# A change to a kernel

A Trainium2 kernel in Tile. Each change is traced through the code before it is run; then its result is given, and at the end why.

## The inputs

From the reference program:

~~~python
D_MODEL = 1024
BATCH = 1
SEQ = 512
DEPTH = 2
GRID_W = 64
CTX_LEN = 256
N_MIXERS = 2
N_ATTN_LAYERS = (DEPTH + N_MIXERS - 1) // N_MIXERS
N_RET_LAYERS = DEPTH // N_MIXERS
HEAD_DIM = 64
N_HEADS = D_MODEL // HEAD_DIM
N_KV_HEADS = N_HEADS // 4
GQA_GROUP = N_HEADS // N_KV_HEADS
WINDOW = 128
ATTN_BLOCK = 128
ATTN_PROJ = (N_HEADS + 2 * N_KV_HEADS) * HEAD_DIM
RET_HEADS = D_MODEL // 256
RET_QK_DIM = D_MODEL // RET_HEADS
RET_V_DIM = 2 * D_MODEL // RET_HEADS
RET_VWIDTH = 2 * D_MODEL
RET_CHUNK = 128
RET_PROJ = 2 * D_MODEL + 2 * RET_VWIDTH
D_FF = -(-8 * D_MODEL // (3 * 256)) * 256
ROPE_BASE = 10000.0
EPS = 1e-6
NEG_INF = -1e30
kernel_name = 'hybrid_swa_sink_retention_dit'
_drawn_inputs = setup_inputs
def setup_inputs(seed: int = 0) -> dict:
    key = jax.random.key(seed)
    ks = jax.random.split(key, 19)
    f32 = jnp.float32
    def nrm(k, shape, scale):
        return jax.random.normal(k, shape, f32) * scale
    gamma = 1.0 - 2.0 ** (-5.0 - np.arange(RET_HEADS))
    decay_init = jnp.asarray(np.log(gamma / (1.0 - gamma)), dtype=f32)
    return {
        'x': nrm(ks[0], (BATCH, SEQ, D_MODEL), 1.0),
        'c': nrm(ks[1], (BATCH, D_MODEL), 1.0),
        'ctx': nrm(ks[2], (BATCH, CTX_LEN, D_MODEL), 1.0),
        'c_ctx': nrm(ks[3], (D_MODEL,), 1.0),
        'ada_w': nrm(ks[4], (DEPTH, D_MODEL, 6 * D_MODEL), 0.5 * D_MODEL ** -0.5),
        'ada_b': nrm(ks[5], (DEPTH, 6 * D_MODEL), 0.02),
        'norm1_g': 1.0 + nrm(ks[6], (DEPTH, D_MODEL), 0.02),
        'norm2_g': 1.0 + nrm(ks[7], (DEPTH, D_MODEL), 0.02),
        'ffn_w_in': nrm(ks[8], (DEPTH, D_MODEL, 2 * D_FF), D_MODEL ** -0.5),
        'ffn_w_out': nrm(ks[9], (DEPTH, D_FF, D_MODEL), D_FF ** -0.5),
        'attn_w_qkv': nrm(ks[10], (N_ATTN_LAYERS, D_MODEL, ATTN_PROJ), D_MODEL ** -0.5),
        'attn_q_norm': 1.0 + nrm(ks[11], (N_ATTN_LAYERS, HEAD_DIM), 0.02),
        'attn_k_norm': 1.0 + nrm(ks[12], (N_ATTN_LAYERS, HEAD_DIM), 0.02),
        'attn_sink': nrm(ks[13], (N_ATTN_LAYERS, N_HEADS), 0.5),
        'attn_w_o': nrm(ks[14], (N_ATTN_LAYERS, N_HEADS * HEAD_DIM, D_MODEL), (N_HEADS * HEAD_DIM) ** -0.5),
        'ret_w_qkvg': nrm(ks[15], (N_RET_LAYERS, D_MODEL, RET_PROJ), D_MODEL ** -0.5),
        'ret_decay_logit': decay_init[None, None, :] + nrm(ks[16], (N_RET_LAYERS, 2, RET_HEADS), 0.01),
        'ret_gn_g': 1.0 + nrm(ks[17], (N_RET_LAYERS, RET_VWIDTH), 0.02),
        'ret_w_o': nrm(ks[18], (N_RET_LAYERS, RET_VWIDTH, D_MODEL), RET_VWIDTH ** -0.5),
    }
def setup_inputs(seed=0):
    import zlib
    import numpy as np
    out = dict(_drawn_inputs(seed))
    spreads = {}
    factors = {'norm1_g': 7.681,
     'norm2_g': 6.412,
     'attn_q_norm': 8.0,
     'attn_k_norm': 8.0,
     'attn_sink': 8.0,
     'ret_gn_g': 8.0}
    for name, (base, spread) in spreads.items():
        noise = np.random.default_rng([zlib.crc32(name.encode()), seed]).standard_normal(out[name].shape)
        drawn = base * np.exp(spread * noise) if base else spread * noise
        out[name] = jnp.asarray(drawn.astype(out[name].dtype))
    for name, factor in factors.items():
        out[name] = (out[name] * factor).astype(out[name].dtype)
    return out
~~~

## The kernel

This version passes the check below. Parts that the changes do not touch are left out, as marked.

~~~python
import math
from contextlib import ExitStack
import concourse.bass as bass
import concourse.tile as tile
from concourse import mybir
from concourse._compat import with_exitstack
F32 = mybir.dt.float32
F32R = mybir.dt.float32r
BF16 = mybir.dt.bfloat16
AF = mybir.ActivationFunctionType
ALU = mybir.AluOpType
P = 128
# ... lines 13 to 42 left out
def dit_kernel(ctx, tc, xT, cT, crow, small, consts, masks, tabs0, tabs1, jtab, adaQ, adaN, adaT, wst, out):
    nc = tc.nc
    mult, add, sub = ALU.mult, ALU.add, ALU.subtract
# ... lines 46 to 50 left out
    rp = ctx.enter_context(tc.tile_pool(name="rp", bufs=1, reuse_waits="tile"))
    psJ = ctx.enter_context(tc.tile_pool(name="psJ", bufs=1, reuse_waits="tile", space=PSUM))
    def T(pool, cols, tag, bufs, dt=F32):
        return pool.tile([P, cols], dt, tag=tag, bufs=bufs, name=tag)
    def pj(n=512):
# ... lines 56 to 75 left out
    def after(ins, others):
        for o in others:
            tc.add_manual_dep(ins.ins, o.ins.name, order, reason="table set turn")
# ... lines 79 to 83 left out
        ins = nc.scalar.activation(*args, **kw)
# ... lines 85 to 88 left out
        ins = nc.scalar.activation(out_, in_, AF.Silu)
# ... lines 90 to 96 left out
    def w_raw(pool=None, bufs=2):
        raw = T(pool or rp, 1024, "wraw", bufs)
        nc.sync.dma_start(raw, wst[wpos[0]])
        wpos[0] += 1
        return raw
    def w_parts(pool, own=2):
        bufs = own
# ... lines 104 to 109 left out
    def next_w(pool, own=2, raw=None, behind=(), low=()):
        raw = raw or w_raw()
        hi, lo = w_parts(pool, own)
        after(nc.scalar.copy(hi, raw), behind)
        after(nc.vector.tensor_tensor(lo, raw, hi, op=sub), low)
# ... lines 115 to 118 left out
        after(nc.tensor.matmul(o, whi, xhi, start=first, stop=False), behind)
# ... lines 120 to 125 left out
        for k in range(KT):
            for w, o in zip(ws, os):
                ins = mm3(o, (w[0][:, k * P:(k + 1) * P], w[1][:, k * P:(k + 1) * P]), hs[k], k == 0, k == KT - 1)
            if k == at and between:
                between([ins])
    def split(t, hi, lo):
        nc.scalar.copy(hi, t)
        return nc.vector.tensor_tensor(lo, t, hi, op=sub)
    def load_stream(s, first=0, end=KT):
        res = []
        if s == 0:
            for k in range(KT):
                t = T(rp, 512, "res", 12)
                nc.sync.dma_start(t, xT[:, k, :])
                res.append(t)
        else:
            for k in range(first, end, 2):
                t = T(rp, 512, "res", 12)
                nc.sync.dma_start(t.rearrange("p (a n) -> p a n", a=2), cT[:, k:k + 2, :])
                res += [t[:, 0:SC], t[:, SC:2 * SC]]
        return res
    def t_sq(n):
        return T(rp, 512, "sq", 2)[:, :n]
    def t_hn(n):
        return T(rp, 512, "hn", 2)[:, :n]
    def t_y(s):
        return T(rp, NTOK[s], f"y{s}", 1)
    def neg_half_rstd(y, z, tot, count):
        first = lnexp(y, tot, AF.Ln, scale=1.0 / count, bias=eps)
        lnexp(y, y, AF.Exp, scale=-0.5)
        square = nc.scalar.activation(z, y, AF.Square, scale=0.5 / math.sqrt(count))
        nc.vector.scalar_tensor_tensor(z, tot, count * EPS, z, add, mult)
        nc.vector.scalar_tensor_tensor(y, z, -0.75, y, add, mult)
        return first, square
    ssq = [None, None]
    def add_square(s, k, t, c=slice(None), eng=nc.vector, tmp=t_sq, fresh=True):
        if k == 0:
            if fresh:
                ssq[s] = t_y(s)
            return nc.scalar.activation(ssq[s][:, c], t[:, c], AF.Square)
        sq = tmp(NTOK[s])[:, c]
        ins = nc.scalar.activation(sq, t[:, c], AF.Square)
        eng.tensor_tensor(ssq[s][:, c], ssq[s][:, c], sq, op=add)
        return ins
    def rms(s, c=slice(None), bank=pj, behind=()):
        y = ssq[s][:, c]
        n = y.shape[1]
        tot = bank()[:, :n]
        after(nc.tensor.matmul(tot, ones, y, start=True, stop=True), behind)
        return neg_half_rstd(y, t_sq(n), tot, D)
    hpool = [None]
    def t_h(s):
        return T(hpool[0], 512, ("h", "hc")[s], (16, 8)[s], F32R)
    def off_grid(pool, cols):
        nc.gpsimd.memset(T(pool, cols, "off%d" % cols, 1), 0.0)
    def h_tiles(s):
        hi = t_h(s)
        if s == 0:
            return hi, t_h(s)
        return hi[:, 0:SC], hi[:, SC:2 * SC]
    def modulate(l, s, which, k, res, h, c=slice(None), t=None, behind=()):
        y = ssq[s][:, c]
        if t is None:
            t = t_hn(y.shape[1])
        after(nc.vector.scalar_tensor_tensor(t, res[k][:, c], acol[l, s, which][:, k:k + 1], y, mult, mult), behind)
        hi, lo = h[0][:, c], h[1][:, c]
        b = mods[l, s][:, 3 * which, k:k + 1]
        nc.scalar.activation(hi, t, AF.Identity, bias=b)
        return nc.vector.scalar_tensor_tensor(lo, t, b, hi, add, sub)
    def norm_mod(l, s, which, res):
        h = []
        for k in range(KT):
            h.append(h_tiles(s))
            last = modulate(l, s, which, k, res, h[k])
        return h, last
    def gated_add(s, l, part, d, o, res):
        return nc.vector.scalar_tensor_tensor(res[d], o, mods[l, s][:, part, d:d + 1], res[d], mult, add)
    def cond_rows(pool):
        cr = T(pool, 2048, "crow", 1)
        nc.sync.dma_start(cr, crow.broadcast_to([P, 2048]))
        for i in range(2):
            silu(cr[:, i * 1024:(i + 1) * 1024], cr[:, i * 1024:(i + 1) * 1024])
        return cr
    tiled = []
    def ada_tile(l, part, d, streams, cr, behind, room, w=None):
        j = part * 8 + d
        if w is None:
            w = T(room, 1024, "adaw", 1 if l else 3)
        (nc.gpsimd if l else nc.sync).dma_start(w, adaT[l, j])
        for s in streams:
            junk = T(rp, 1024, "y0", 1, BF16) if l else T(room, 1024, "junk", 1, BF16)
            tiled.append(nc.vector.tensor_tensor_reduce(junk, w, cr[:, s * 1024:(s + 1) * 1024], 1.0,
                                                 sm_t[:, C_ADAB + l * 48 + j:C_ADAB + l * 48 + j + 1], mult, add,
                                                        mods[l, s][:, part, d:d + 1]))
            after(tiled[-1], behind)
    A = ExitStack()
    psA = A.enter_context(tc.tile_pool(name="psA", bufs=1, reuse_waits="tile", space=PSUM))
    hpool[0] = A.enter_context(tc.tile_pool(name="hA", bufs=1, reuse_waits="tile", side="right"))
    pT = lambda: T(psA, 512, "pT", 2)
    pO = lambda: T(psA, 512, "pO", 1)
    def cond_columns(pool):
        t = T(pool, 256, "ccol", 1).rearrange("p (k c) -> p k c", c=32)
        nc.vector.memset(t, 0.0)
        silu(t[:, :, 0:2], sm_t[:, C_C:C_C + 16].rearrange("p (k s) -> p k s", s=2))
        return t
    ccol = cond_columns(hpool[0])
    ln_exp_turn()
    def unit_load(u):
        w = []
        for kk in range(4):
            w.append(T(st_p, 1024, "adan", 8))
            nc.sync.dma_start(w[kk], adaN[u, kk])
        return [t[:, a * 512:(a + 1) * 512] for t in w for a in range(2)]
    def ada_unit(u, w, bank=pT, ccol=ccol):
        part, d0 = u // 2, u % 2 * 4
        o = bank()[:, 0:P]
        for k in range(KT):
            for j in range(4):
                nc.tensor.matmul(o[32 * j:32 * j + 32, :], ccol[:, k, :], w[k][:, j * P:(j + 1) * P],
                                 start=k == 0, stop=k == KT - 1)
        rows = t_sq(P)
        nc.scalar.copy(rows, o)
        def finish():
            t = bank()[:, 0:P]
            nc.tensor.transpose(t, rows, ident)
            tv = t.rearrange("p (j c) -> p c j", c=32)
            for s in range(2):
                nc.vector.tensor_tensor(mods[0, s][:, part, d0:d0 + 4], tv[:, s, :],
                                        sm_t[:, C_ADAB + 4 * u:C_ADAB + 4 * u + 4], op=add)
        return finish
    def ada_quarter_load(q):
        w = [T(st_p, 1024, "adan", 8) for _ in range(4)]
        for i in (2, 3, 0, 1):
            nc.sync.dma_start(w[i], adaQ[q, i // 2, i % 2])
        return w
    def quarter_product(o, w, part):
        for k2 in range(4):
            for j in range(4):
                k = 2 * k2 + j // 2
                c0 = (k % 4) * 256 + j % 2 * P
                nc.tensor.matmul(o[32 * j:32 * j + 32, part * P:(part + 1) * P], ccol[:, k, :],
                                 w[2 * part + k // 4][:, c0:c0 + P], start=k2 == 0, stop=k2 == 3)
    def quarter_columns(q, t, s, parts=(0, 1)):
        tv = t.rearrange("p (f h d c) -> p c h f d", f=2, h=2, d=2)
        bias = sm_t[:, C_ADAB:C_ADAB + 16].rearrange("p (f d) -> p f d", f=2)[:, :, 2 * q:2 * q + 2]
        f = slice(parts[0], parts[-1] + 1)
        col = mods[0, s][:, f, 2 * q:2 * q + 2]
        nc.vector.tensor_tensor(col, tv[:, s, 0, f], bias[:, f], op=add)
        nc.vector.tensor_tensor(col, tv[:, s, 1, f], col, op=add)
        if 1 in parts:
            fold_gain(0, s, 0, 2 * q, 2 * q + 2)
    def ada_quarter(q, w, copy, scale_fill, shift_fill, middle=None):
        o, t = pT()[:, 0:256], pT()[:, 0:256]
        scales, shifts = (T(st_p, P, "rows", 2) for _ in range(2))
        quarter_product(o, w, 1)
        copy(scales, o[:, P:])
        scale_fill()
        nc.tensor.transpose(t[:, P:], scales, ident)
        quarter_columns(q, t, 0, (1,))
        if middle:
            middle()
        quarter_product(o, w, 0)
        nc.scalar.copy(shifts, o[:, 0:P])
        shift_fill()
        nc.tensor.transpose(t[:, 0:P], shifts, ident)
        return lambda: quarter_columns(q, t, 0, (0,)), lambda: quarter_columns(q, t, 1)
    AK = ExitStack()
    akv = AK.enter_context(tc.tile_pool(name="akv", bufs=1, reuse_waits="tile"))
    psS = ExitStack()
# ... lines 295 to 297 left out
    h, raw = [[], []], []
# ... lines 299 to 302 left out
    def raw_cols(i, c):
        return raw[i][:, c] if i < 2 else raw[i][c.start // 512][:, c.start % 512:c.start % 512 + c.stop - c.start]
# ... lines 305 to 308 left out
    def low(i, c):
# ... lines 310 to 313 left out
    raw = [T(rp, 1024, "wraw", 2) for _ in range(2)]
    raw += [key_room(), key_room()]
# ... lines 316 to 384 left out
    def values(s, q, tiles=None):
# ... lines 386 to 399 left out
    def key_room_w(raw=None, behind=()):
        if raw is None:
            raw = w_raw()
            raw = raw[:, 0:512], raw[:, 512:1024]
        hi, lo = [], []
        for c in range(2):
            hi.append(T(akv, 512, "k", 8, F32R))
            lo.append(T(akv, 512, "k", 8, F32R))
            after(nc.scalar.copy(hi[c], raw[c]), behind)
            nc.vector.tensor_tensor(lo[c], raw[c], hi[c], op=sub)
# ... lines 410 to 439 left out
    with tc.manual_schedule(engines={mybir.EngineType.PE, mybir.EngineType.DVE, mybir.EngineType.Activation}):
# ... lines 441 to 452 left out
        hidden0(0, 0, 1, between=(lambda: low(0, quarters[0]), lambda: low(1, quarters[0])), shifts=c0)
# ... lines 454 to 456 left out
        low(2, HEAD)
# ... lines 458 to 462 left out
        hidden0(0, 2, 3, between=(lambda: low(0, quarters[1]), lambda: low(1, quarters[1])), shifts=c0, at=1)
        c1()
        high(2, BACK)
        low(2, BACK)
# ... lines 467 to 469 left out
        low(0, quarters[2])
        low(1, quarters[2])
# ... lines 472 to 481 left out
        low(3, HEAD)
        keys(0, 2)
        hidden0(1, 0, 1)
        low(0, quarters[3])
        low(1, quarters[3])
# ... lines 487 to 497 left out
        low(3, BACK)
# ... lines 499 to 541 left out
    def make_q(j, w=None, raw=None, behind=()):
        w = w or cut(next_w(None, 0, raw, behind, behind))
# ... lines 544 to 711 left out
    for piece in make_q(1, raw=q_raw[1], behind=[key_last[1]]):
# ... lines 713 to 716 left out
    streams = []
    def load_streams():
        context = load_stream(1)
        streams.extend(((0, load_stream(0)), (1, context)))
# ... lines 721 to 739 left out
    def last_room_w():
        raw, lo = w_raw(), T(akv, 1024, "rope0", 1, F32R)
        hi = [T(akv, 512, "k", 8, F32R) for _ in range(2)]
        for c in range(2):
            cs = slice(512 * c, 512 * c + 512)
            after(nc.scalar.copy(hi[c], raw[:, cs]), copied[-1:])
            nc.vector.tensor_tensor(lo[:, cs], raw[:, cs], hi[c], op=sub)
        return [(hi[k // 4][:, k % 4 * P:k % 4 * P + P], lo[:, k * P:k * P + P]) for k in range(KT)]
    def out_part(s, d, k0, k1, bank=pj):
# ... lines 749 to 754 left out
        ins = gated_add(s, 0, 2, d, begun[s, d], streams[s][1])
        add_square(s, d, streams[s][1][d])
# ... lines 757 to 830 left out
    (_, xr), (_, cres) = streams
# ... lines 832 to 854 left out
    psF = F.enter_context(tc.tile_pool(name="psF", bufs=1, reuse_waits="tile", space=PSUM))
    Q = ExitStack()
    hq = Q.enter_context(tc.tile_pool(name="hq", bufs=1, reuse_waits="tile", side="right"))
    fp = F.enter_context(tc.tile_pool(name="fp", bufs=1, reuse_waits="tile"))
# ... lines 859 to 914 left out
        rounded[0] = nc.scalar.copy(a[:, c], t)
        return nc.vector.tensor_tensor(a[:, c.start + WIDE:c.stop + WIDE], t, a[:, c], op=sub)
    def project_half(w, i, tag):
        o = bank(tag)
        project(w, [A[k, i] for k in range(KT)], o)
        return o
    def gate_half(w, i):
        t = t_hn(384)
        silu(t, project_half(w, i, "X"))
        return t
    def plain(w, ts=()):
        a = new_act()
        ts = [*ts, *(gate_half(w[0], i) for i in range(len(ts), 2))]
        for i in range(2):
            finish_half(a, i, ts[i], project_half(w[1], i, "Y"))
        return a
    def first_two(w, w1):
        a, ts = new_act(), []
        for i in range(2):
            X, Y = bank("X"), bank("Y")
            project_pair(w, [A[k, i] for k in range(KT)], (X, Y), None if i else context_shape)
            t = t_sq(384)
            silu(t, X)
            finish_half(a, i, t, Y)
            if i == 0:
                ts.append(gate_half(w1[0], 0))
                w1.append(spare_w(context_scaled[3:4], context_scaled[3:4]))
        return a, plain(w1, ts)
    def raw_turn():
        raws[0] += 1
        return w_raw(None if raws[0] % 3 else fp, 2 if raws[0] % 3 else 1)
    def ada_next(behind):
        if ada_q and f >= ADA_FROM:
            ada_tile(*ada_q.pop(0), cr, [behind], fp)
    last_product, copies, rounded, copied_up = [None], [], [None], []
    def seven(middle=None):
        g, u = raw_turn(), raw_turn()
        l_, r_ = slice(0, 512), slice(512, 1024)
        b11 = w_parts(fp, 1)
        after(nc.scalar.copy(b11[0], g), copied_up if f == PLAIN + 1 else [])
        nc.vector.tensor_tensor(b11[1], g, b11[0], op=sub)
        t1 = T(fp, 512, "bhi", 1, F32R), T(fp, 512, "blo", 1, F32R)
        nc.vector.tensor_tensor(g[:, l_], u[:, l_], g[:, l_], op=sub)
        split(g[:, l_], *t1)
        nc.vector.tensor_tensor(g[:, l_], u[:, r_], g[:, l_], op=sub)
        nc.vector.tensor_tensor(g[:, r_], g[:, r_], g[:, l_], op=sub)
        b24 = w_parts(fp, 1)
        high = nc.scalar.copy(b24[0], g)
        half = nc.vector.tensor_tensor(b24[1], g, b24[0], op=sub)
        if middle:
            for ins in thirds:
                after(ins, [high])
            middle()
        nc.vector.tensor_tensor(u[:, l_], u[:, r_], u[:, l_], op=sub)
        b3 = w_parts(fp, 1)
        third = nc.scalar.copy(b3[0], u)
        nc.vector.tensor_tensor(b3[1], u, b3[0], op=sub)
        if cr:
            ada_next(half)
        X, Y, Z = bank("X"), bank("Y"), bank("Z")
        c11, c12, c22, c21 = t_hn(384), t_hn(384), t_sq(384), t_sq(384)
        a = new_act()
        product(Y, operand["11"], b11, 0, True)
        ins = [nc.scalar.copy(c11, Y)]
        after(rounded[0], ins)
        after(third, ins)
        product(X, operand["12"], b11, 512, True)
        nc.vector.tensor_tensor(c11, c11, X, op=add)
        silu(c11, c11)
        product(Y, operand[2], b24, 0, False)
        copies[:] = [nc.scalar.copy(c12, Y)]
        product(Z, operand[1], t1, 0, True)
        copies.append(nc.scalar.copy(c21, Z))
        product(Y, operand[3], b3, 0, False)
        copied_up[:] = [nc.scalar.copy(c22, Y)]
        nc.vector.tensor_tensor(c22, c22, c21, op=add)
        product(Z, operand[4], b3, 512, False)
        nc.vector.tensor_tensor(c12, c12, Z, op=add)
        finish_half(a, 0, c12, c11)
        last_product[0] = product(Y, operand["22"], b24, 512, False)
# ... lines 995 to 1004 stand in the diff
        for c in range(2):
            hi, lo = (T(ep, 768, "aq", 8, F32R)[:, 0:512] for _ in range(2))
            src = raw[:, 512 * c:512 * c + 512]
            after(nc.scalar.copy(hi, src), copies[:1])
            nc.vector.tensor_tensor(lo, src, hi, op=sub)
            w[0].append(hi)
            w[1].append(lo)
        copies.pop(0)
        return w
    def out_products(o, wd, c0, acts, c, step, behind=(), ks=None):
        gsz = len(acts)
        for k in ks or range(gsz):
            a, b = divmod(c0 + k * step, 512)
            ws = [x[a][:, b:b + P] if isinstance(x, list) else x[:, c0 + k * step:c0 + k * step + P] for x in wd]
            mm3(o, ws, (acts[k][:, c], acts[k][:, c.start + WIDE:c.stop + WIDE]), k == 0, k == gsz - 1,
                () if k else behind)
    def output(acts):
        nd = 1024 // (len(acts) * P)
        w = []
        for d in range(KT):
            if len(w) * nd <= d:
                w.append(next_w(fp, 1, raw_turn()))
            for s, res, c in streams:
                o = bank("Z")[:, 0:SC] if s else pj()
                out_products(o, w[d // nd], d % nd * P, acts, c, nd * P)
                ins = gated_add(s, 0, 5, d, o, res)
                if cr and s == 0 and d % 2:
                    ada_next(ins)
    def last_output(acts):
        w, added, begun = [], [], []
        def sum_up(s, d, o, res, part, fresh):
            added.append(nc.vector.scalar_tensor_tensor(res[d][:, part], o, mods[0, s][:, 5, d:d + 1],
                                                        res[d][:, part], mult, add))
            add_square(s, d, res[d], part, eng=nc.gpsimd if s else nc.vector, fresh=fresh)
        for s, res, c, part in ((0, xr, HALVES[0], HALVES[0]), (1, cres, slice(SX, WIDE), slice(0, SC)),
                                (0, xr, HALVES[1], HALVES[1])):
# ... lines 1041 to 1047 stand in the diff
                else:
                    begun.append(o)
                    out_products(o, w[0], d * P, acts, c, 2 * P, last_product, range(3))
                    if not d:
                        continue
                    for i, p in enumerate(begun):
                        out_products(p, w[0], i * P, acts, c, 2 * P, ks=(3,))
                    sum_up(s, 0, begun[0], res, part, True)
                    for ins in tiled[-2:]:
                        after(ins, added)
                sum_up(s, d, o, res, part, s == 1 or c.start == 0)
                if s and d == 2:
                    ln_exp_turn()
                    rms(0, HALVES[0], lambda: bank("X"))
                elif d == 2 and c.start and not s:
                    rms(1, bank=lambda: bank("Y"))
    def unit(u):
        w = [T(hq, 768, "aq", 20)[:, 0:512] for _ in range(KT - 4 * (u == 11))]
        if u == 11:
            more = T(fp, 2048, "crow", 1)
            w += [more[:, i * 512:(i + 1) * 512] for i in range(4)]
        for k in range(KT):
            nc.sync.dma_start(w[k], adaN[u, k // 2][:, k % 2 * 512:k % 2 * 512 + 512])
        return ada_unit(u, w, pj, columns)
    ada_q = []
    for i in range(2 * KT):
        ada_q += [(1, 2 + (2 * i + e) // KT, (2 * i + e) % KT, (0,)) for e in range(2)]
        ada_q.append((1, i // KT, i % KT, (0, 1)))
    wsel[0] = 0
    raws = [0]
    cr = None
    w01 = [next_w(fp, 1)]
    latent_shape(w01)
    first = first_two(w01, [next_w(fp, 1, low=shaped[-1])])
    columns = cond_columns(hq)
    ends = [unit(10), unit(11)]
    token_sums()
    f, prev = 0, None
    for gsz in FFN_GROUPS:
        acts = []
        for i in range(gsz):
            if f < PLAIN:
                acts.append(first[f])
                if f == 1:
                    ends.pop(0)()
            else:
                a, end = seven(last_sum if f == PLAIN else None)
                acts.append(a)
                if f == PLAIN:
                    ends.pop(0)()
                    cr = cond_rows(fp)
                if i or f == PLAIN + 2:
                    ada_next(end)
            if i == 0 and prev is not None:
                output(prev)
            f += 1
        prev = acts
    assert not ada_q
    Q.close()
    H = ExitStack()
    hpool[0] = H.enter_context(tc.tile_pool(name="hR", bufs=1, reuse_waits="tile", side="right"))
    wsel[0] = 2
    last_output(prev)
    F.close()
    E.close()
    for l, s, w in ((1, 0, 0), (1, 1, 0), (1, 0, 1)):
        fold_gain(l, s, w)
    wsel[0] = 0
    R = ExitStack()
    hS = H.enter_context(tc.tile_pool(name="hS", bufs=1, reuse_waits="tile", side="right"))
    psR = R.enter_context(tc.tile_pool(name="psR", bufs=1, reuse_waits="tile", space=PSUM))
    qw = R.enter_context(tc.tile_pool(name="qw", bufs=1, reuse_waits="tile"))
    qa = R.enter_context(tc.tile_pool(name="qa", bufs=1, reuse_waits="tile"))
    qp = R.enter_context(tc.tile_pool(name="qp", bufs=1, reuse_waits="tile"))
    W4 = lambda n: T(psR, 512, n, 2)
    h_sum = [(T(hS, 512, "sA", 16, F32R), T(hS, 512, "sA", 16, F32R)) for _ in range(KT)]
    h_first = [T(hpool[0], 512, "aq", 12, F32R) for _ in range(4)]
    h_rest = [(T(hpool[0], 512, "aq", 12, F32R), T(hpool[0], 512, "aq", 12, F32R)) for _ in range(4)]
    chunk_base = wpos[0]
    def chunk(i, own=False):
        raw = T(qw, 1024, "wx", 4) if own else T(rp, 1024, "wraw", 2)
        nc.sync.dma_start(raw, wst[i])
        return raw
    def split_chunk(raw, behind=(), low=()):
        hi, lo = w_parts(qp)
        after(nc.scalar.copy(hi, raw), behind)
        last_split[0] = nc.vector.tensor_tensor(lo, raw, hi, op=sub)
        after(last_split[0], low)
        return hi, lo
    last_split, hm = [None], []
    def t_qk(dt=F32R):
        return T(hpool[0], 512, "qk", 8, dt)
    def operands(first, sums):
        def of(n):
            if isinstance(n, int):
                return lambda k: [a[:, HALVES[n % 2 if n < 3 else n == 3]] for a in sums[2 * k + (n in (2, 3))]]
            return lambda k: first(4 * (n[1] == "2") + k, int(n[0]) - 1)
        return of
    def token_sums(hm, part, sh2, sums, behind=()):
        q1, q2 = HALVES
        shift = mods[1, 0][:, part]
        nc.vector.tensor_tensor(sh2[:, 0:4], shift[:, 0:4], shift[:, 4:8], op=add)
        for k in range(4):
            t1, t2 = hm[k], hm[k + 4]
            after(nc.vector.scalar_tensor_tensor(t2[:, q2], t1[:, q2], sh2[:, k:k + 1], t2[:, q2], add, add), behind)
            nc.vector.tensor_tensor(t1[:, q2], t1[:, q1], t1[:, q2], op=sub)
            nc.vector.scalar_tensor_tensor(t1[:, q1], t2[:, q2], shift[:, k:k + 1], t1[:, q1], sub, sub)
            nc.vector.scalar_tensor_tensor(t2[:, q1], t2[:, q1], shift[:, k + 4:k + 5], t1[:, q1], add, sub)
            for i, t in enumerate((t2, t1)):
                last = split(t, *sums[2 * k + i])
        return last
    def first_quarters(k, half):
        if k < 4:
            return h_first[k][:, 0:SC], h_first[k][:, SC:2 * SC]
        return [a[:, HALVES[half]] for a in h_rest[k - 4]]
    quarter_of = operands(first_quarters, h_sum)
    def latent_norm(ks, half, behind=()):
        b, y, c = mods[1, 0], ssq[0], HALVES[half]
        for k in ks:
            if not half:
                hm.append(t_qk(F32))
            t = hm[k][:, c]
            after(nc.vector.scalar_tensor_tensor(t, xr[k][:, c], acol[1, 0, 0][:, k:k + 1], y[:, c], mult, mult), behind)
            if k < 4 and half:
                continue
            hi, lo = first_quarters(k, half)
            nc.scalar.activation(hi, t, AF.Identity, bias=b[:, 0, k:k + 1])
            nc.vector.scalar_tensor_tensor(lo, t, b[:, 0, k:k + 1], hi, add, sub)
    h_ctx = []
    def context_norm():
        h, last = norm_mod(1, 1, 0, cres)
        h_ctx.extend(h)
        return last
    def context_half(i):
        return lambda k: h_ctx[4 * i + k]
    def product_q(o, a, w, first):
        for k in range(4):
            xhi, xlo = a(k)
            for e in range(2):
                ws = slice(k * 256 + e * P, k * 256 + e * P + P)
# ... lines 1188 to 1191 left out
    def product_v(os, a, w, first, tiles=(0, 1)):
# ... lines 1193 to 1242 left out
        ins = product_v(Y, quarter_of("11"), w, True, (0,))
# ... lines 1244 to 1256 left out
    b11, Yv, vt, ins = values_first(b11)
    rms(0, HALVES[1], bank=pj, behind=[ins])
    for hd in range(RH):
# ... lines 1260 to 1347 left out
        for ins in [] if hd else late:
# ... lines 1349 to 1458 left out
        def turned(c):
            for e, (hi, lo) in enumerate(yt):
# ... lines 1461 to 1463 left out
                low = nc.vector.scalar_tensor_tensor(lo[:, c], t, gn, hi[:, c], mult, sub)
            return high, low
# ... lines 1466 to 1506 left out
        def first_weights(room, behind=(), low=()):
            raw = w_raw()
            hi, lo = room()
            ahead.append((hi, lo))
            after(nc.scalar.copy(hi, raw), behind)
            after(nc.vector.tensor_tensor(lo, raw, hi, op=sub), low)
# ... lines 1513 to 1542 left out
        scaled.append(rms(0, HALVES[0], behind=behind)[1])
# ... lines 1544 to 1547 left out
    psF = F.enter_context(tc.tile_pool(name="psF", bufs=1, reuse_waits="tile", space=PSUM))
    fa = F.enter_context(tc.tile_pool(name="fa", bufs=1, reuse_waits="tile"))
    fp = F.enter_context(tc.tile_pool(name="fp", bufs=1, reuse_waits="tile"))
# ... lines 1551 to 1563 left out
        muls.append(nc.vector.tensor_tensor(t, t, uo, op=mult))
# ... lines 1565 to 1580 left out
    def seven(added, behind=()):
# ... lines 1582 to 1586 left out
        after(nc.vector.tensor_tensor(b11[1], g, b11[0], op=sub), behind)
        split(u[:, 512:1024], *b22)
        sums = quarter_sums(g, u)
        if added:
            after(sums[0], muls[-1:])
            after(sums[1], added[:1])
        for (hi, lo), t, i in ((b14, g, 1), (b32, u, 2)):
            after(nc.scalar.copy(hi, t), finished[-1:] if added else [])
            after(nc.vector.tensor_tensor(lo, t, hi, op=sub), added[i:i + 1])
        X, Y, Z = (T(psF, 512, n, 2)[:, 0:SC] for n in "XYZ")
# ... lines 1597 to 1619 left out
    def output(acts, final):
# ... lines 1621 to 1623 left out
        for d in range(KT):
# ... lines 1625 to 1631 left out
            added.append(gated_add(0, 1, 5, d, o, xr))
# ... lines 1633 to 1635 left out
    f, prev, added = 0, None, []
    for gsz in FFN_GROUPS:
        acts = []
        for i in range(gsz):
            if f < 2:
                acts.append(first[f])
            elif f == 2:
                w = [next_w(fp, behind=scaled), next_w(fp, behind=done[-1:], low=done[-1:])]
                token_sums(hm, 3, sh2, sA, done[7:8])
                acts.append(plain(w))
            else:
                acts.append(seven(added if f == 3 else [], finished[-1:] + added[2:3] if f == 4 else []))
# ... lines 1648 to 1776 left out
~~~

## The check

Each version is built for the chip and then run in the instruction-level simulator with its race detector on. The run must end, and the outputs must be finite and agree with the reference within bounds. A version can fail by a data race, a semaphore race, a deadlock, NaN or inf, wrong values, a read of memory that it has not written, or a refusal by the build. The simulator fills memory that was never written with NaN and refuses most reads of bytes that still belong to an earlier tile. Tile gives a tile its slot at its first write; tiles of one tag take their slots in the order in which the code first writes them, while other ready work may be reordered; a deadlock over slots is found when the kernel is built.

## Change 1, to the kernel above

~~~diff
--- before.py
+++ after.py
@@ -995,10 +995,12 @@
         silu(c21, Y)
         return a, finish_half(a, 1, c22, c21)
     streams = ((0, xr, slice(0, SX)), (1, cres, slice(SX, WIDE)))
+    spared = []
     def spare_w(behind=(), low=()):
         raw, w = w_raw(), (T(fp, 1024, "wraw", 1, F32R), T(fp, 1024, "adaw", 1, F32R))
         after(nc.scalar.copy(w[0], raw), behind)
-        after(nc.vector.tensor_tensor(w[1], raw, w[0], op=sub), low)
+        spared[:] = [nc.vector.tensor_tensor(w[1], raw, w[0], op=sub)]
+        after(spared[0], low)
         return w
     def token_room_w():
         raw, w = raw_turn(), ([], [])
@@ -1041,7 +1043,9 @@
             for d in range(KT):
                 if len(w) * 2 <= d:
                     w.append((token_room_w, token_room_w, lambda: next_w(fp, 1, raw_turn()),
-                              lambda: spare_w(added[1:2]))[len(w)]())
+                              lambda: spare_w(added[0:1]))[len(w)]())
+                    if len(w) == 4:
+                        after(added[3], spared)
                 o = bank("Z")[:, 0:SC] if d % 2 else pj(SC)
                 if s or c.start or d > 1:
                     out_products(o, w[d // 2], d % 2 * P, acts, c, 2 * P, last_product)
~~~

### Trace

1. The diff, hunk by hunk.
 - `spared = []` is added before `spare_w`. In `spare_w`, the DVE subtract that writes `w[1]` (fp, tag "adaw", 1 buf) is now kept in `spared`. Its `low` edges are unchanged.
 - In `last_output`, the fourth weight is made with `added[0:1]` instead of `added[1:2]`. When `len(w) == 4`, `after(added[3], spared)` is drawn. No tile, shape, tag or DMA changes.

2. Names. `spared` is bound before `first_two` calls `spare_w(context_scaled[3:4], context_scaled[3:4])`. That call fills it with an early subtract. Does `last_output` see the stale one? The tuple element `lambda: spare_w(added[0:1])` runs inside `w.append(...)`, before the `if len(w) == 4` line, and `spared[:] = [...]` overwrites the list. The edge therefore names the new subtract.

3. Indices. First pass, (0, xr, HALVES[0]):
 - d=0: `token_room_w`, first product part, `continue`.
 - d=1: both begun products end; `sum_up(s, 0, ...)` gives `added[0]`, the two last `tiled` are put behind it, then `added[1]`.
 - d=2: second weight, `added[2]`. d=3: `added[3]`. d=4: third weight, `added[4]`. d=5: `added[5]`.
 - d=6: 3*2 <= 6, so the fourth weight is made with six entries in `added`. `added[3]` exists and is the d=3 sum.
 After that, 4*2 <= d never holds for d up to 7, so the edge is drawn once.

4. The edge runs from an instruction traced later (the subtract at d=6) to one traced earlier (`added[3]`). Is a backward edge workable? `tc.add_manual_dep` records edges and scheduling happens when the context exits. `for ins in tiled[-2:]: after(ins, added)` has the same direction. The question left is whether it closes a cycle.

5. What the subtract needs, followed back.
 - `w[1]`, tag "adaw", one slot: the last `ada_tile` weight held it. Its readers are `tiled[-2:]`, since the final `ada_q` entry has streams (0, 1). They wait for `added[0]` only, because `added` held one entry when that loop ran. Chain: `added[0]`, `tiled`, subtract, `added[3]`; no return.
 - `w[0]`, the copy on ScalarE: it follows `added[0]` and takes the single fp "wraw" slot, whose earlier holder is a raw from `raw_turn`, read only by its split.
 - `raw`, rp "wraw", two slots: freed by the splits of preceding raws, that is by the weights for d=0..5 at the latest.

6. Does any of those splits wait on `added[3]` or later? The two token weights go to ep "aq" tiles behind `copies[:1]`, which are instructions of the last `seven`. They must be ready for d=0..3 anyway. The third is `next_w(fp, 1, raw_turn())` with empty `behind` and `low`. Its parts come from `w_parts`, whose body is left out; printed earlier users of those fp parts are `seven` and `output`, all before `last_output`. The split needs no sum of this pass. No cycle is shown.

7. Side effects of holding `added[3]`. Its bank is "Z" (d odd). Whatever the depth of "Z", d=5 or d=7 may wait for that bank. Does the subtract wait for the d=5 product? By step 5 it needs no matmul beyond `added[0]` and the last `seven`, so PE may stall but resumes.
 The square of d=3 takes an "sq" tile after `added[3]`. "sq" tiles are written in code order, so d=4 and on wait too. Neither the copy nor the subtract writes an "sq" tile.

8. The "y0" tag: `junk` of `tiled` and `ssq[0]` share one slot. `ssq[0]` is first written by the Square after `added[0]`, once the junk is released. That is independent of `added[3]`.

9. Moving the copy from `added[1]` to `added[0]`: did the old edge guard bytes? The copy reads `raw` and writes `w[0]`. `added[1]` reads its PSUM bank, `mods` and `res[1]`. No bytes are shared, and Tile tracks slot reuse itself, so this alters issue order only. The sum at d=3 computes the same expression on the same operands. The weights for d=6, 7 are still complete before their matmuls, by the tracked reads of `w[0]` and `w[1]`.

10. DVE order: `added[0]`, `tiled`, the third weight's subtract, the new subtract, `added[3]` is a valid order. The added edge is on DVE itself. ScalarE needs only `raw` and `added[0]` for the copy, while the d=3 Square may stand behind it.

11. Forecast: a pass. The riskiest point is a slot deadlock through "adaw" or "wraw" now that `added[3]` waits for the subtract. It closes on `after(ins, added)` having been evaluated with only `added[0]` in the list, and on the third weight having no `behind`. The residual doubt is the unprinted `w_parts`.

Verdict before the run: it passes the check (chance of passing: 87 in 100).

### Result

The version passed the check.

## Why change 1 passed

A near version deadlocked:

~~~text
DeadlockException: Deadlock detected!
Tile adaw_9208 (needed by I-9210, InstTensorTensor from kernel.py::1003) is waiting for a slot of tag 'adaw' (without tag= or offset=, a tile's tag is its name) of pool 'fp' (bufs=1); all of that tag's slots are held by adaw_9068.
Tile sq_9162 (needed by I-9163, InstActivation from kernel.py::167) is waiting for a slot of tag 'sq' (without tag= or offset=, a tile's tag is its name) of pool 'rp' (bufs=2); all of that tag's slots are held by sq_9118, sq_9145.
[cut]
~~~

From that version to this one:

~~~diff
--- before.py
+++ after.py
@@ -207,8 +207,7 @@
             silu(cr[:, i * 1024:(i + 1) * 1024], cr[:, i * 1024:(i + 1) * 1024])
         return cr
-    tiled, tile_streams = [], []
+    tiled = []
     def ada_tile(l, part, d, streams, cr, behind, room, w=None):
         j = part * 8 + d
-        tile_streams.append(streams)
         if w is None:
             w = T(room, 1024, "adaw", 1 if l else 3)
@@ -1045,8 +1044,7 @@
                 if len(w) * 2 <= d:
                     w.append((token_room_w, token_room_w, lambda: next_w(fp, 1, raw_turn()),
-                              lambda: spare_w(added[1:2]))[len(w)]())
+                              lambda: spare_w(added[0:1]))[len(w)]())
                     if len(w) == 4:
-                        for ins in last_tile:
-                            after(ins, spared)
+                        after(added[3], spared)
                 o = bank("Z")[:, 0:SC] if d % 2 else pj(SC)
                 if s or c.start or d > 1:
@@ -1060,4 +1058,6 @@
                         out_products(p, w[0], i * P, acts, c, 2 * P, ks=(3,))
                     sum_up(s, 0, begun[0], res, part, True)
+                    for ins in tiled[-2:]:
+                        after(ins, added)
                 sum_up(s, d, o, res, part, s == 1 or c.start == 0)
                 if s and d == 2:
@@ -1074,5 +1074,5 @@
             nc.sync.dma_start(w[k], adaN[u, k // 2][:, k % 2 * 512:k % 2 * 512 + 512])
         return ada_unit(u, w, pj, columns)
-    ada_q, last_tile = [], []
+    ada_q = []
     for i in range(2 * KT):
         ada_q += [(1, 2 + (2 * i + e) // KT, (2 * i + e) % KT, (0,)) for e in range(2)]
@@ -1107,5 +1107,4 @@
             f += 1
         prev = acts
-    last_tile += tiled[-len(tile_streams[-1]):]
     assert not ada_q
     Q.close()
~~~

The weak place is the single fp "adaw" slot. The last `ada_tile` weight holds it until the two last `tiled` instructions have read it, and the subtract kept in `spared` needs it for `w[1]`. So `tiled` must be able to finish without that subtract. Here `for ins in tiled[-2:]:` / `after(ins, added)` runs when `added` holds one entry, so they wait only for the d=0 sum. The new edge `after(added[3], spared)` then points away from them: first sum, `tiled`, subtract, `added[3]`.

The near version instead had `for ins in last_tile:` / `after(ins, spared)`, with `last_tile` filled from the tail of `tiled`. Those readers waited for the subtract, and the subtract waited for their slot. The message shows it: adaw_9208, needed by the InstTensorTensor I-9210, waits while adaw_9068 holds every slot. That adaw_9068 is the last ada weight is likely; the message does not name its readers. The blocked sq_9162 is likely a consequence: `junk` shares "y0" with `ssq[0]`, so the squares and their sums stall.

The rule, from the message and the code: a one-buffer slot passes on only after its holder's readers, so no reader may wait for the next writer.

On a chip. No chip run of this version is shown, and a pass in the simulator leaves that open.

The trace in hindsight. Step 5 decided it: the last `tiled` pair waits for `added[0]` alone, so "adaw" is freed before the subtract.

Step 6 is false in "printed earlier users of those fp parts are `seven` and `output`": `w01 = [next_w(fp, 1)]` and `next_w(fp, 1, low=shaped[-1])` also ask for fp parts. They too precede `last_output`, so its conclusion stands.

Step 10 is false in "ScalarE needs only `raw` and `added[0]` for the copy": the copy also needs the fp "wraw" slot, as step 5 says.

Steps 6 and 11 lean on the left-out `w_parts`; the pass settles that no deadlock arises there in the build.

To carry over. When an order edge is moved around a tile in a one-buffer tag, list the readers of the slot's present holder and check that none of them waits, directly or through other edges, for the instruction that first writes the next tile.
